# A change to a kernel

A Trainium2 kernel in raw Bass. Each change is traced through the code before it is run; then its result is given, and at the end why.

## The inputs

From the reference program:

~~~python
D_MODEL = 1024
BATCH = 1
SEQ = 256
DEPTH = 2
GRID_W = 64
CTX_LEN = 256
EPS = 1e-6
F_FLOOR = 1e-20
N_MOD = 6
HG_WIDTH = 512
HG_HEADS = 4
HG_DIM = HG_WIDTH // HG_HEADS
CHUNK = 16
SC_WIDTH = 512
SC_HALF = SC_WIDTH // 2
CONV_W = 3
IN_COLS = 5 * HG_WIDTH + 3 * SC_WIDTH
SPLITS = tuple(HG_WIDTH * i for i in range(1, 6)) + (5 * HG_WIDTH + SC_WIDTH, 5 * HG_WIDTH + 2 * SC_WIDTH)
PEER_HEADS = 8
PEER_QDIM = 256
PEER_HALF = PEER_QDIM // 2
N_KEYS = 128
N_EXPERTS = N_KEYS * N_KEYS
PEER_TOPK = 16
PEER_BLOCK = 128
DEPTH_2 = 4
N_MIXERS = 3
N_META = 16
NORM_EPS = 1e-6
FOX_HEADS = 16
FOX_HEAD_DIM = D_MODEL // FOX_HEADS
FOX_Q_BLOCK = 128
FOX_IN = 4 * D_MODEL + FOX_HEADS
GLA_HEADS = 4
GLA_DK = D_MODEL // 2 // GLA_HEADS
GLA_DV = D_MODEL // GLA_HEADS
GLA_GATE_RANK = 16
GLA_GATE_NORMALIZER = 16.0
GLA_CHUNK = 64
GLA_QK = GLA_HEADS * GLA_DK
GLA_V = GLA_HEADS * GLA_DV
GLA_IN = 2 * GLA_QK + 2 * GLA_V + GLA_GATE_RANK
GDN_HEADS = 8
GDN_DK = 128
GDN_DV = 128
def setup_inputs(seed=0):
    out = dict(first_inputs(seed))
    for name, value in second_inputs(seed + 1).items():
        if name != "x":
            out[name + "_2"] = value
    return out
def setup_inputs(seed=0):
    import zlib
    import numpy as np
    out = dict(_drawn_inputs(seed))
    spreads = {}
    factors = {'ctx': 2.673,
     'c_ctx': 3.692,
     'fox_q_gain_2': 8.0,
     'fox_k_gain_2': 8.0,
     'gla_o_gain_2': 4.93,
     'gdn_o_gain_2': 7.38}
    for name, (base, spread) in spreads.items():
        noise = np.random.default_rng([zlib.crc32(name.encode()), seed]).standard_normal(out[name].shape)
        drawn = base * np.exp(spread * noise) if base else spread * noise
        out[name] = __import__('jax').numpy.asarray(drawn.astype(out[name].dtype))
    for name, factor in factors.items():
        out[name] = (out[name] * factor).astype(out[name].dtype)
    return out
~~~

## The kernel

This version passes the check below. Parts that the changes do not touch are left out, as marked.

~~~python
import numpy as np
from collections import namedtuple
from contextlib import ExitStack, contextmanager
from itertools import chain
import concourse.bass as bass
from concourse import mybir
from concourse.alu_op_type import AluOpType as ALU
F32 = mybir.dt.float32
F32R = mybir.dt.float32r
I32 = mybir.dt.int32
U32 = mybir.dt.uint32
ACT = mybir.ActivationFunctionType
AX = mybir.AxisListType.X
P = 128
D = 1024
KD = D // P
EPS = 1e-6
SEQ = 256
TWO = 2 * SEQ
DEPTH = 2
HG_HEADS = 4
# ... lines 22 to 28 left out
T2 = META + SEQ
# ... lines 30 to 33 left out
D_FF = 2816
KF = D_FF // P
# ... lines 36 to 87 left out
class Program:
    def __init__(self, nc):
        self.nc, self.stages, self.used, self.done, self.signals = nc, 0, 0, 0, []
@contextmanager
def stage(k, name, signals, carried=(), pool_computes=False):
    k.stages += 1
    sems = [k.nc.alloc_semaphore(f"{name}_{s}_{k.stages}") for s in signals.split()]
    settle(k, 2)
    k.signals.append(sems + list(carried))
    with k.nc.Block(no_gpsimd_drain=not pool_computes) as block:
        yield block, namedtuple("Signals", signals)(*sems)
def settle(k, kept):
    old = k.signals.pop(0) if len(k.signals) >= kept else []
# ... lines 101 to 104 left out
def sbuf(k, es, name, shape, dtype=F32):
    k.stages += 1
    return es.enter_context(k.nc.sbuf_tensor(f"{name}_{k.stages}", shape, dtype))
# ... lines 108 to 119 left out
def plan_weights(a):
    units = []
    def chunks(w, order):
        for c in order:
            units.append((w[c], w.shape[-1]))
    for l in range(DEPTH):
        chunks(a.w_in[l], (*range(4, 12), *range(4), *range(12, 32)))
# ... lines 127 to 129 left out
        chunks(a.w_out[l], range(8))
        chunks(a.peer_wq[l], range(16))
    for i in range(4):
# ... lines 133 to 135 left out
        chunks(extra[j], range(extra.shape[1]))
        chunks(w_in[j], range(w_in.shape[1]))
        chunks(w_out[j], range(8))
        gate_up = a.w_gate_up_2[i]
        for c in range(KF):
            chunks(gate_up, (c, KF + c))
        for c in range(KD):
            for k0 in range(0, KF, KD):
                n = min(KD, KF - k0) * P
# ... lines 145 to 150 left out
class Norm:
    signals = "squares added sum logged root scaled shifted"
    def __init__(self, k, x, T, gain, shift, out, scaled=False):
        self.k, self.x, self.T, self.gain, self.shift, self.out, self.scaled = k, x, T, gain, shift, out, scaled
    def place(self, es):
        k, T = self.k, self.T
        self.sq = self.out
        self.total = sbuf(k, es, "total", [P, T])
        self.rstd = self.total
        self.bank = k.bank[BANKS - 1][:, 0:T]
    def done(self, s):
        return s.scaled if self.shift is None else s.shifted
# ... lines 163 to 172 left out
    def act_shift(self, act, s, c):
        if self.shift is not None:
# ... lines 175 to 183 left out
    def dve_add(self, dve, s):
        for c in range(1, KD):
# ... lines 186 to 188 left out
            dve.tensor_tensor(self.total[:, :], self.sq[:, 0, :] if c == 1 else self.total[:, :], self.sq[:, c, :],
                              ALU.add).then_inc(s.added, 1)
    def dve_scale(self, dve, s, c):
        if c == 0:
            dve.wait_ge(s.root, 1)
        if self.shift is not None:
            last = dve.tensor_tensor(self.out[:, c, :], self.x[:, c, :], self.rstd[:, :], ALU.mult)
        else:
            for t0, n, g in self.gain(c):
                last = dve.scalar_tensor_tensor(out=self.out[:, c, t0:t0 + n], in0=self.x[:, c, t0:t0 + n], scalar=g,
                                                in1=self.rstd[:, t0:t0 + n], op0=ALU.mult, op1=ALU.mult)
        last.then_inc(s.scaled, 1)
def rms_norm(k, name, x, T, gain, out, sp_side):
    norm = Norm(k, x, T, gain, None, out)
    with ExitStack() as es, stage(k, name, norm.signals + " loaded") as (block, s):
        norm.place(es)
        @block.sync
        def _(sp):
            sp_side(sp, s)
        @block.scalar
        def _(act):
            norm.act_squares(act, s)
            norm.act_root(act, s)
        @block.tensor
        def _(pe):
            norm.pe_sum(pe, s)
        @block.vector
        def _(dve):
            norm.dve_add(dve, s)
            for c in range(KD):
                norm.dve_scale(dve, s, c)
LAG = 4
SIDE_BANKS = (BANKS - 2, BANKS - 1)
class Steps:
    def __init__(self, program):
        self.program = program
        self.need = next(program, None)
    def run(self, evicted, most=2):
        for _ in range(most):
            if self.need is not None and self.need <= evicted:
                self.need = next(self.program, None)
    def finish(self):
        while self.need is not None:
            self.need = next(self.program, None)
def nothing(eng, s):
    return iter(())
def open_weights(k, es):
    k.w_high, k.w_low = (sbuf(k, es, n, [P, SPLIT, D], F32R) for n in ("w_high", "w_low"))
    k.fresh = k.made = k.used
# ... lines 238 to 244 stand in the diff
    made_from, k.made = k.made, min(len(k.units), k.used + (SPLIT - 1 if ahead else 0))
    made_to = k.made
# ... lines 247 to 252 stand in the diff
        unit_of += [(c, j) for j in range(o[0])]
        last_unit.append(len(unit_of) - 1)
    evictions, gone, evicted = [], 0, []
    for u in range(n_units):
        here = []
        while gone < len(outs) and last_unit[gone] <= u and len(here) < 2 and (gain is None or u >= LAG):
            here.append(gone)
            gone += 1
        evictions.append(here)
        evicted.append(gone)
    evictions[-1] += range(gone, len(outs))
    before = lambda u: evicted[u - 1] if u > 0 else 0
    def width(u):
        return k.units[u][1]
    with ExitStack() as es, stage(k, name, "x_high x_low took squares added sum logged root scaled shifted " + signals,
                                  pool_computes=pool_computes) as (block, s):
        if split_x is None:
            high, low = (sbuf(k, es, n, [P, KT, T], F32R) for n in ("x_high", "x_low"))
        else:
            high, low = split_x
        if gain is not None:
            sq = k.H[:, :, 0:T]
            total = sbuf(k, es, "total", [P, T])
            total_bank = k.bank[SIDE_BANKS[1]][:, 0:T]
        rooted = norm is not None and not norm.scaled
        together = 3 if norm is not None else 1
        if rooted:
            norm.place(es)
        @block.sync
        def _(sp):
            if sp_side is not None:
                sp_side(sp, s)
            for u in range(made_from, made_to - ring_kept):
                sp.wait_ge(k.low_made, count(u))
                load_unit(k, sp, u + RING)
            if sp_end is not None:
                sp_end(sp, s)
        if pool_side is not None:
            @block.gpsimd
            def _(pool):
                pool_side(pool, s)
        @block.tensor
        def _(pe):
            steps = None
            if rooted:
                fill(k, pe, 16, 0)
                norm.pe_sum(pe, s)
                fill(k, pe, 14, 0)
            elif norm is not None:
                fill(k, pe, 10, 0)
            elif split_x is None:
                fill(k, pe, 4, 0)
            for u, (c, j) in enumerate(unit_of):
                n, m, t0, nt = outs[c]
                if j == 0 and c >= outs_banks:
                    pe.wait_ge(s.took, c - outs_banks + 1)
                pe.wait_ge(k.low_made, count(first + u))
                slot = (first + u) % SPLIT
                if 0 < u < together:
                    continue
                if u == 0 and together > 1:
                    for v in range(1, together):
                        pe.wait_ge(k.low_made, count(first + v))
                    for t in range(KD):
                        pe.wait_ge(s.x_low, t + 1)
                        ends = []
                        for v in range(together):
                            slot = (first + v) % SPLIT
                            for n_pass, (w, xx) in enumerate(((k.w_high, high), (k.w_high, low), (k.w_low, high))):
                                last = pe.matmul(k.bank[v][0:m, 0:nt], w[:, slot, t * m:(t + 1) * m], xx[:, t, t0:t0 + nt],
                                                 start=(t == 0 and n_pass == 0), stop=(t == KD - 1 and n_pass == 2))
                            ends.append(last)
# ... lines 325 to 338 stand in the diff
                    pe.matmul(total_bank, k.ones, total[:, :], start=True, stop=True).then_inc(s.sum, 1)
                if u == lag:
                    if gain is not None or rooted:
                        pe.wait_ge(s.logged, 1)
                    steps = Steps(pe_side(pe, s))
                if u > lag:
                    steps.run(before(u))
            if steps is not None:
                steps.finish()
            pe.wait_ge(s.took, len(outs) - 2)
            fill(k, pe, tail, (len(outs) - 3) % outs_banks)
        @block.scalar
        def _(act):
            made = made_from
            def make(end):
                nonlocal made
                while made < min(made_to, end):
                    act.wait_ge(k.landed[made % RING], 16 * (made // RING + 1))
                    if made - SPLIT >= fresh:
                        act.wait_ge(k.unit_done, count(made - SPLIT))
                    act.copy(k.w_high[:, made % SPLIT, 0:width(made)], k.ring[:, made % RING, 0:width(made)]).then_inc(k.high_made, 1)
                    made += 1
            if rooted:
                norm.act_squares(act, s)
            make(first + together)
            if rooted:
                norm.act_root(act, s)
            if split_x is None:
                for t in range(KT):
                    if norm is not None:
                        norm.act_shift(act, s, t)
                        act.wait_ge(norm.done(s), t + 1)
                    if gain is None:
                        act.copy(high[:, t, :], x[:, t, :]).then_inc(s.x_high, 1)
                    else:
                        act.mul(high[:, t, :], x[:, t, :], gain[:, t:t + 1]).then_inc(s.x_high, 1)
            make(first + SPLIT)
            if gain is not None:
                for c in range(KD):
                    act.activation(sq[:, c, :], x[:, c, :], ACT.Square).then_inc(s.squares, 1)
            steps = Steps(act_side(act, s))
            for u in range(n_units):
                make(first + u + SPLIT)
                if gain is not None and u == 2:
                    act.wait_ge(s.sum, 1)
# ... lines 384 to 388 left out
            if tables:
                load_tables(act)
        @block.vector
        def _(dve):
            made = made_from
            def make(end):
                nonlocal made
                while made < min(made_to, end):
                    dve.wait_ge(k.high_made, count(made))
                    n = width(made)
                    dve.tensor_tensor(k.w_low[:, made % SPLIT, 0:n], k.ring[:, made % RING, 0:n],
                                      k.w_high[:, made % SPLIT, 0:n].bitcast(F32), ALU.subtract).then_inc(k.low_made, 1)
# ... lines 401 to 406 left out
            if split_x is None:
                for t in range(KT):
                    if rooted and t + 1 < KT:
                        norm.dve_scale(dve, s, t + 1)
                    dve.wait_ge(s.x_high, t + 1)
                    if gain is None:
                        dve.tensor_tensor(low[:, t, :], x[:, t, :], high[:, t, :].bitcast(F32), ALU.subtract).then_inc(s.x_low, 1)
                    else:
                        dve.scalar_tensor_tensor(out=low[:, t, :], in0=x[:, t, :], scalar=gain[:, t:t + 1], in1=high[:, t, :].bitcast(F32),
                                                 op0=ALU.mult, op1=ALU.subtract).then_inc(s.x_low, 1)
            make(first + SPLIT)
            if gain is not None:
                for c in range(1, KD):
# ... lines 420 to 422 left out
                    dve.tensor_tensor(total[:, :], sq[:, 0, :] if c == 1 else total[:, :], sq[:, c, :], ALU.add).then_inc(s.added, 1)
            steps = Steps(dve_side(dve, s))
            for u in range(n_units):
                make(first + u + SPLIT)
                for c in evictions[u]:
                    dve.wait_ge(k.unit_done, count(first + last_unit[c]))
                    if gain is None:
                        evict(dve, c, k.bank[c % outs_banks], s).then_inc(s.took, 1)
                    else:
                        if c == 0:
                            dve.wait_ge(s.root, 1)
                        evict(dve, c, k.bank[c % outs_banks], s, total).then_inc(s.took, 1)
                steps.run(before(u), dve_steps)
            steps.finish()
def copy(k, eng, out, in_):
    if eng is k.nc.scalar:
        return eng.copy(out, in_)
    return eng.tensor_copy(out, in_)
def transpose_chunks(k, name, jobs):
    groups = [jobs[i:i + 4] for i in range(0, len(jobs), 4)]
    with stage(k, name, "turned act_took dve_took") as (block, s):
        @block.tensor
        def _(pe):
            for g, group in enumerate(groups):
                if g >= BANKS:
                    pe.wait_ge((s.act_took, s.dve_took)[g % 2], (g - BANKS) // 2 + 1)
                for i, (out, in_) in enumerate(group):
                    m, n = in_.shape
                    last = pe.transpose(k.bank[g % BANKS][0:n, i * P:i * P + m], in_, k.ident[0:m, 0:m])
                last.then_inc(s.turned, 1)
        def take(eng, mine, took):
            for g, group in enumerate(groups):
                if g % 2 == mine:
                    eng.wait_ge(s.turned, g + 1)
                    for i, (out, in_) in enumerate(group):
                        m, n = in_.shape
# ... lines 459 to 468 left out
def opening(k, a, norm):
    n_groups = MOD_FIRST // 4
    slots = " ".join(f"landed{n}" for n in range(MOD_FIRST))
    with ExitStack() as es, stage(k, "open", slots + " small const tables tokens cleared done took turned biased multiplied order exps subs folded "
                                  + norm.signals) as (block, s):
# ... lines 474 to 483 left out
        def _(sp):
# ... lines 485 to 491 left out
            for dst, src in ((k.both[:, :, :], a.both), (k.fox_b[:, :], a.fox_b), (k.gdn_ab[:, :], a.gdn_ab)):
                sp.dma_start(dst, src).then_inc(s.tables, 16)
# ... lines 494 to 497 left out
            sp.wait_ge(s.tables, 16 * 3)
# ... lines 499 to 539 left out
        def _(dve):
            order = Order(dve, s.order)
            lb = k.small("lb_logits").rearrange("p (l n) -> p l n", l=DEPTH)
            def take(g):
                dve.wait_ge(s.turned, g + 1)
                bias = k.small("b_mod")[:, 4 * g:4 * g + 4].unsqueeze(2).broadcast_to([P, 4, 2])
                dve.tensor_tensor(k.mods[:, 0, 4 * g:4 * g + 4, :], k.bank[4 + g % 2][:, 0:8].rearrange("p (c q) -> p c q", q=2),
                                  bias, ALU.add).then_inc(s.biased, 1)
# ... lines 548 to 556 left out
            order(dve.tensor_tensor(total[:, :], e[:, 0, :], e[:, 1, :], ALU.add))
# ... lines 558 to 560 left out
            order(dve.tensor_tensor(total[:, :], e[:, 0, :], e[:, 1, :], ALU.add))
            order(dve.tensor_tensor(k.lower[:, 0, :], e[:, 0, :], e[:, 0, :], ALU.subtract))
            order(dve.tensor_tensor(k.lower[:, 1, :], total[:, :], e[:, 0, :], ALU.subtract))
            order(dve.tensor_scalar(k.upper[:, :, :], k.lower[:, :, :], -1.0, 1.0, ALU.mult, ALU.add))
            dve.wait_ge(s.const, 16)
            dve.tensor_reduce(k.fold[:, :], k.ident.rearrange("p (four c) -> p c four", four=4), AX, ALU.add).then_inc(s.folded, 1)
# ... lines 567 to 573 left out
def gain_of(k, dve, l, n):
    scale0, name = ((8, "norm1_g"), (32, "norm2_g"))[n]
    gain = k.small(name)[:, l * KD:(l + 1) * KD].unsqueeze(2).broadcast_to([P, KD, 2])
    dve.scalar_tensor_tensor(out=k.gain[:, l, n, :, :], in0=k.mods[:, l, scale0:scale0 + KD, :], scalar=1.0, in1=gain, op0=ALU.add, op1=ALU.mult)
class Modulation:
    bank = (BANKS - 2, BANKS - 1)
# ... lines 580 to 607 left out
        bank = k.bank[self.bank[half]]
# ... lines 609 to 632 left out
    def dve_bias(self, dve):
# ... lines 634 to 638 left out
        for half, own, m in ((0, 0, MOD_FIRST), (1, self.half - 1, DEPTH * 48 - 1)):
            dve.tensor_tensor(mods[:, m, :], self.turned(half)[:, 0, own, :], bias[:, m:m + 1].broadcast_to([P, 2]), ALU.add)
# ... lines 641 to 643 left out
            last = dve.tensor_tensor(part, self.turned(half)[:, :, o0:o0 + self.half - 1, :], by, ALU.add)
# ... lines 645 to 652 left out
class HgrnSide:
    signals = "turned side_took sig gated fed logs order summed"
    def __init__(self, k, l, values, z, sums, low, gate):
        self.k, self.l, self.values, self.z, self.sums, self.low, self.gate = k, l, values, z, sums, low, gate
# ... lines 657 to 666 left out
    def act(self, act, s):
        k, l, z, sums, low = self.k, self.l, self.z, self.sums, self.low
        def gates(n):
# ... lines 670 to 674 left out
            act.activation(sums[:, n, :], sums[:, n, :], ACT.Identity, scale=upper, bias=lower).then_inc(s.gated, 1)
            act.mul(z[:, n, :], z[:, n, :], upper)
        def logs(n):
            act.wait_ge(s.fed, n + 1)
            act.activation(low[:, n, :], low[:, n, :], ACT.Ln, scale=2.0 ** 60)
# ... lines 680 to 708 left out
    def dve(self, dve, s):
        k, sums, low = self.k, self.sums, self.low
# ... lines 711 to 713 left out
        def feed(n):
            dve.wait_ge(s.gated, n + 1)
            dve.tensor_scalar(low[:, n, :], sums[:, n, :], 1e-20, 2.0 ** -60, ALU.max, ALU.min)
            dve.tensor_scalar(sums[:, n, :], sums[:, n, :], 2.0 ** -60, None, ALU.max).then_inc(s.fed, 1)
        def scan(n, cols):
            return dve.tensor_tensor_scan(sums[:, n, cols], one, low[:, n, cols], 0.0, ALU.mult, ALU.add)
        def begin(n):
            dve.wait_ge(s.logs, n + 1)
            order(dve.tensor_tensor(low[:, n, :], sums[:, n, :], low[:, n, :], ALU.add))
            return scan(n, first)
        def end(n):
            last = scan(n, second)
            if n >= HG_HEADS:
                order(last)
                order(dve.tensor_copy(k.back_total[:, n - HG_HEADS:n - HG_HEADS + 1], sums[:, n, TWO - 1:TWO]))
                order(dve.tensor_tensor(sums[:, n, :], low[:, n, :], sums[:, n, :], ALU.subtract))
# ... lines 730 to 743 left out
def hgrn_attention(k, q, key, bc, att, mod=None):
# ... lines 745 to 754 left out
    with ExitStack() as es, stage(k, "attend", "logged keyed minused neighbours apart decayed scaled scored copied took") as (block, s):
# ... lines 756 to 759 left out
        shape = lambda m: [P, HG_HEADS, SEQ // (2 * m), m]
# ... lines 761 to 767 left out
        def far_apart(eng, m, d):
            far = 1 - d
            return eng.tensor_tensor(halves(grow(m), m, far), halves(bc[:, d, :, :], m, far), middle(d, m).broadcast_to(shape(m)), ALU.subtract)
        def near_apart(eng, m, d):
            return eng.tensor_tensor(halves(kh(m), m, d), middle(d, m).broadcast_to(shape(m)), halves(bk[:, d, :, :], m, d), ALU.subtract)
# ... lines 773 to 827 left out
        def _(dve):
# ... lines 829 to 855 left out
            dve.tensor_tensor(kh(0), key[:, 0, :, :], key[:, 1, :, :], ALU.add).then_inc(s.scaled, 1)
# ... lines 857 to 897 left out
def hgrn_outputs(k, s0, q, gate, key, bc, att, from_state, out, conv, mod=None):
    share = mod.share(4 if from_state else 2) if mod else ()
    early, late = (share[:2], share[2:]) if from_state else (share[:0], share)
    with ExitStack() as es, stage(k, "outputs", "grown fed mixed squares sums logged root order conv", pool_computes=True) as (block, s):
# ... lines 902 to 975 left out
def hgrn_states(k, s0, key, bc, mod=None, conv=None):
    share = mod.share(4) if mod else ()
    early, late = share[:2], share[2:]
    with ExitStack() as es, stage(k, "states", "grown fed turned took summed conv", pool_computes=True) as (block, s):
# ... lines 980 to 1026 left out
class ShortConv:
# ... lines 1028 to 1033 left out
    def run(self, pool, s):
# ... lines 1035 to 1040 left out
        for tap in (0, 2):
            order(pool.tensor_tensor(product[:, :, :], u[:, :, :], weights(tap), ALU.mult))
            for c in (slice(0, 2), slice(2, 4)):
# ... lines 1044 to 1050 left out
                last = pool.tensor_tensor(yy[:, :, :, dst], yy[:, :, :, dst], pp[:, :, :, src], ALU.add)
# ... lines 1052 to 1056 left out
def residual_project(k, name, x, gate, seqs):
    t0, t1 = seqs[0] * SEQ, (seqs[-1] + 1) * SEQ
    def evict(dve, c, bank, s):
        for q in seqs:
            half = slice(q * SEQ, (q + 1) * SEQ)
            last = dve.scalar_tensor_tensor(out=k.X[:, c, half], in0=bank[:, q * SEQ - t0:(q + 1) * SEQ - t0],
                                            scalar=gate[:, c, q:q + 1], in1=k.X[:, c, half], op0=ALU.mult, op1=ALU.add)
        return last
    stream(k, name, [(1, P, 0, t1 - t0)] * KD, x[:, :, t0:t1], evict, tables=True)
def token_mixer_1(k, l, norm):
    with ExitStack() as es:
# ... lines 1068 to 1070 left out
        outs = [(1, P, 0, TWO)] * 12 + [(1, P, SEQ, SEQ) if last_layer else (1, P, 0, TWO)] * 20
        with ExitStack() as inner:
            values = sbuf(k, inner, "values", [P, HG_HEADS, TWO])
            open_weights(k, inner)
            def evict(dve, c, bank, s):
                t0, n = outs[c][2:]
                at = c if c < 8 else c - 4
                return dve.tensor_copy(values[:, c - 8, :] if c in range(8, 12) else proj[:, at, t0:t0 + n], bank[:, 0:n])
            gate = lambda c: proj[:, 12 + c, outs[16 + c][2]:TWO]
            side = HgrnSide(k, l, values, proj[:, 0:8, :], H, proj[:, 20:28, :], gate)
            stream(k, "w_in", outs, H[:, :, :], evict, norm=norm, ahead=False, tables=True, signals=side.signals,
                   pe_side=side.pe, act_side=side.act, dve_side=side.dve)
# ... lines 1083 to 1128 left out
class Choice:
# ... lines 1130 to 1158 left out
    def choose(self, dve, s, g):
# ... lines 1160 to 1165 left out
        for kind in range(2):
            if kind == 0:
                sets = list(zip(values, pair(best), pair(where)))
            else:
# ... lines 1170 to 1172 left out
                dve.tensor_tensor(cand[:, :, :], best[:, 0, :].unsqueeze(2).broadcast_to(full),
                                  best[:, 1, :].unsqueeze(1).broadcast_to(full), ALU.add).then_inc(s.step, 1)
# ... lines 1175 to 1177 left out
            for low in (0, 8):
                part8 = slice(low, low + 8)
# ... lines 1180 to 1191 left out
                if low == 0:
# ... lines 1193 to 1222 left out
        for half in range(2):
            last = dve.tensor_reduce(index[:, half, :], hot[:, half, :, :], AX, ALU.add)
# ... lines 1225 to 1228 left out
        dve.scalar_tensor_tensor(out=self.expert[:, i % 2, h * TOPK:(h + 1) * TOPK], in0=index[:, 0, :], scalar=float(N_KEYS),
                                 in1=index[:, 1, :], op0=ALU.mult, op1=ALU.add).then_inc(s.chosen, 1)
def peer(k, a, l, tiles, norm):
    H = k.H
    with ExitStack() as es:
        T0, T = tiles[0] * P, len(tiles) * P
        qr = sbuf(k, es, "qr", [P, 2 * PEER_HEADS, T])
        choice = Choice(k, es)
        early = EarlyRows(k, es, l, 3 if len(tiles) > 2 else SLOTS - 2)
        with ExitStack() as inner:
# ... lines 1239 to 1249 left out
            def act_side(act, s):
# ... lines 1251 to 1256 left out
            def dve_side(dve, s):
# ... lines 1258 to 1267 left out
            stream(k, "peer_wq", [(1, P, 0, T)] * (2 * PEER_HEADS), H[:, :, T0:T0 + T],
                   lambda dve, c, bank, s: dve.tensor_copy(qr[:, c, :], bank[:, 0:T]), norm=norm, ahead=False,
                   signals="keys scored scores step spread chosen grown", pe_side=pe_side, act_side=act_side, dve_side=dve_side, sp_side=sp_side,
                   pool_side=pool_side, lag=LAG - 1, dve_steps=4 if len(tiles) > 2 else 3, ring_kept=RING)
        hT = sbuf(k, es, "hT", [P, len(tiles), D])
        peer_experts(k, a, l, tiles, qr, hT, choice, early)
def peer_experts(k, a, l, tiles, qr, hT, choice, early):
# ... lines 1275 to 1280 left out
    with ExitStack() as es, stage(k, "experts", slots + " hturned hrows scored took step chosen spread grown weights dotted "
# ... lines 1282 to 1315 left out
        def _(pool):
            for n in range(E, N):
# ... lines 1318 to 1322 left out
                if last_user(n) is not None:
# ... lines 1324 to 1430 left out
        def _(dve):
# ... lines 1432 to 1439 left out
            def add_out(i):
# ... lines 1441 to 1443 left out
                for c in range(KD):
                    last = dve.scalar_tensor_tensor(out=k.X[:, c, cols], in0=k.bank[6 + c // 4][:, (c % 4) * P:(c % 4 + 1) * P],
                                                    scalar=k.mods[:, l, 40 + c, t // 2:t // 2 + 1], in1=k.X[:, c, cols],
                                                    op0=ALU.mult, op1=ALU.add)
                last.then_inc(s.added, 1)
            for n in range(N):
# ... lines 1450 to 1460 left out
                dve.tensor_tensor_reduce(junk[:, n % 2, :], slot(n)[:, 0:D], hT[:, i, :], 1.0, 0.0, ALU.mult, ALU.add,
# ... lines 1462 to 1470 left out
    gain = both_ways(lambda c: k.gain[:, l, 0, c, :])
# ... lines 1472 to 1477 left out
    gain = both_ways(lambda c: k.gain[:, l, 1, c, :])
# ... lines 1479 to 1484 left out
def project_residual_2(k, name, x, n_units=1, split_x=None, t0=0, out=None):
    T = T2 - t0
    def sp_end(sp, s):
        for c in range(KD):
            sp.wait_ge(s.took, c + 1)
            sp.dma_start(out[:, c, :], k.Y[:, c, t0:T2]).then_inc(k.stored, 16)
        sp.wait_ge(k.stored, 16 * KD)
    stream(k, name, [(n_units, P, 0, T)] * KD, x,
           lambda dve, c, bank, s: dve.tensor_tensor(k.Y[:, c, t0:T2], bank[:, 0:T], k.Y[:, c, t0:T2], ALU.add),
           split_x=split_x, tables=True, sp_end=None if out is None else sp_end)
def turn_values(k, values, v, at, job):
    bank = lambda c: k.bank[SIDE_BANKS[(job + c) % 2]]
# ... lines 1497 to 1505 left out
    def act_side(act, s):
# ... lines 1507 to 1512 left out
    return pe_side, act_side
def head_norms(k, name, sets, ones, width, mean=True, gated=None):
    chunks = [(x, c) for x, _ in sets for c in range(KD)]
    with ExitStack() as es, stage(k, name, "squares summed logged root normed") as (block, s):
        sq = sbuf(k, es, "sq", [P, len(chunks), T2])
        rstd = sbuf(k, es, "rstd", [P, len(chunks), T2])
        @block.scalar
        def _(act):
            load_tables(act)
            for n, (x, c) in enumerate(chunks):
                act.activation(sq[:, n, :], x[:, c, :], ACT.Square).then_inc(s.squares, 1)
            for n in range(len(chunks)):
# ... lines 1525 to 1527 left out
            for n in range(0, len(chunks), 2):
# ... lines 1529 to 1531 left out
        def _(pe):
            for n in range(len(chunks)):
# ... lines 1534 to 1537 left out
            pe.wait_ge(s.logged, len(chunks) - BANKS + 1)
            fill(k, pe, 20, 0)
        @block.vector
        def _(dve):
            for n in range(0, len(chunks), 2):
                dve.wait_ge(s.root, n // 2 + 1)
                x, c = chunks[n]
                dve.scalar_tensor_tensor(out=x[:, c:c + 2, :], in0=x[:, c:c + 2, :], scalar=sets[n // KD][1], in1=rstd[:, n:n + 2, :],
                                         op0=ALU.mult, op1=ALU.mult).then_inc(s.normed, 1)
            if gated is not None:
                out, gate = gated
                dve.wait_ge(s.normed, len(chunks) // 2)
                dve.tensor_tensor(out, sets[0][0], gate, ALU.mult)
def fox(k, a, j, gain):
    H = k.H
    with ExitStack() as es:
# ... lines 1554 to 1558 left out
        with ExitStack() as inner:
# ... lines 1560 to 1568 left out
            def evict(dve, c, bank, s, root):
# ... lines 1570 to 1581 left out
            def act_side(act, s):
# ... lines 1583 to 1609 left out
            def dve_side(dve, s):
# ... lines 1611 to 1614 left out
                order(dve.tensor_scalar(f[:, 0, :], f[:, 0, :], k.fox_b[:, j:j + 1], None, ALU.add))
# ... lines 1616 to 1620 left out
                order(dve.tensor_tensor_scan(f[:, 1, :], k.ones[0:FOX_HEADS, 0:1].broadcast_to([FOX_HEADS, T2]), f[:, 0, :], 0.0, ALU.mult, ALU.add))
# ... lines 1622 to 1626 left out
            stream(k, "fox_in", [(1, FOX_HEADS, 0, T2)] + [(1, P, 0, T2)] * 32, k.Y[:, :, :], evict, gain=gain, tables=True, tail=10,
                   signals="order absd expd lned head_squares head_summed head_root normed side_took turned",
                   pe_side=pe_side, act_side=act_side, dve_side=dve_side)
        fox_attention(k, q, kk, v, gate, f)
    t0 = META if j == 1 else 0
    project_residual_2(k, "fox_out", H[:, :, t0:T2], t0=t0)
def fox_attention(k, q, kk, v, gate, f):
# ... lines 1634 to 1640 left out
    with ExitStack() as es, stage(k, "attention", "cleared ends_high ends_low high low rows scored lowest exped rcp normed turned copied mixed gated", pool_computes=True) as (block, s):
# ... lines 1642 to 1671 left out
        def score(pe, n):
# ... lines 1673 to 1675 left out
            if kind == "last":
                bank = score_bank(n, 0)
                pe.wait_ge(s.low, 4 * (h + 1))
# ... lines 1679 to 1705 left out
        def mix(pe, n):
# ... lines 1707 to 1710 left out
            if pair >= 2:
                pe.wait_ge(s.gated, pair - 1)
# ... lines 1713 to 1739 left out
        def _(dve):
            def make_low(c):
                for x, high, low in ((q, q_high, q_low), (kk, k_high, k_low)):
                    dve.wait_ge(s.high, 2 * c + (1 if x is q else 2))
                    n = low.shape[2]
                    dve.tensor_tensor(low[:, c, :], x[:, c, 0:n], high[:, c, :].bitcast(F32), ALU.subtract).then_inc(s.low, 1)
            dve.wait_ge(s.cleared, 4)
            for j in range(4):
                dve.wait_ge(s.ends_high, j + 1)
                own, chunks, cols = end_of(j)
                dve.tensor_tensor(end_low[own, chunks, cols], q[own, chunks, 2 * P:T2], end_high[own, chunks, cols].bitcast(F32),
# ... lines 1751 to 1757 left out
            for n in range(NS + 3):
                if n < NS:
# ... lines 1760 to 1763 left out
                    for r in range(rows_of[n]):
                        for i, (cols, mask) in enumerate(parts(n)):
                            if mask is None:
# ... lines 1767 to 1769 left out
                            last = dve.tensor_tensor_reduce(pr[:, b, r, cols], score_bank(n, r)[:, cols], allowed, 1.0, -NEG, ALU.add, ALU.min,
# ... lines 1771 to 1785 left out
                if n >= 3 and steps[n - 3][0] == "pair":
                    pair = steps[n - 3][1]
                    dve.wait_ge(s.mixed, pair + 1)
                    dve.tensor_tensor(H[:, pair, 0:T2], mix_bank(pair)[:, 0:T2], gate[:, pair, :], ALU.mult).then_inc(s.gated, 1)
        @block.scalar
        def _(act):
            def make_high(c):
                act.copy(q_high[:, c, :], q[:, c, 0:2 * P]).then_inc(s.high, 1)
                act.copy(k_high[:, c, :], kk[:, c, :]).then_inc(s.high, 1)
            act.wait_ge(s.cleared, 4)
            for j in range(4):
                own, chunks, cols = end_of(j)
                act.copy(end_high[own, chunks, cols], q[own, chunks, 2 * P:T2]).then_inc(s.ends_high, 1)
# ... lines 1799 to 1830 left out
def gla(k, a, gain):
    H = k.H
    NH = 4
    with ExitStack() as es:
# ... lines 1835 to 1838 left out
        low = sbuf(k, es, "low", [16, T2])
# ... lines 1840 to 1843 left out
        with ExitStack() as inner:
# ... lines 1845 to 1849 left out
            def evict(dve, c, bank, s, root):
                if c == 0:
                    return dve.tensor_tensor(low[:, :], bank[0:16, 0:T2], root[0:16, :], ALU.mult)
# ... lines 1853 to 1860 left out
            def pe_side(pe, s):
                for h in range(NH):
# ... lines 1863 to 1866 left out
                    pe.matmul(side_bank(h), alpha[:, h * P:(h + 1) * P], low[:, :], start=True, stop=True).then_inc(s.made, 1)
# ... lines 1868 to 1870 left out
            def dve_side(dve, s):
                order = Order(dve, s.order)
                bias = k.small("gla_b_alpha_2")
                for h in range(NH):
                    yield 3 + h
                    dve.wait_ge(s.made, h + 1)
                    dve.tensor_scalar(z[:, h, :], side_bank(h), bias[:, h:h + 1], None, ALU.add).then_inc(s.biased, 1)
# ... lines 1878 to 1888 left out
                for h in range(NH):
                    yield 14 + h
                    last = dve.tensor_tensor_scan(b[:, h, :], one, z[:, h, :], 0.0, ALU.mult, ALU.add)
                order(last)
            def act_side(act, s):
# ... lines 1894 to 1904 left out
            stream(k, "gla_in", [(1, 16, 0, T2)] + [(1, P, 0, T2)] * 24, k.Y[:, :, :], evict, gain=gain, tables=True, tail=10,
                   signals="made biased order ready expd lned side_took turned",
                   pe_side=pe_side, act_side=act_side, dve_side=dve_side, pool_side=pool_side, pool_computes=True)
# ... lines 1908 to 1949 left out
    project_residual_2(k, "gla_out", H[:, :, 0:T2])
def gla_attention(k, q, kk, b, att):
# ... lines 1952 to 1954 left out
    with ExitStack() as es, stage(k, "gla_attend", "apart decayed scaled scored took order", pool_computes=True) as (block, s):
# ... lines 1956 to 2050 left out
def gdn(k, a, gain):
    H = k.H
    NH = GDN_HEADS
    with ExitStack() as es:
# ... lines 2055 to 2057 left out
        with ExitStack() as es1:
# ... lines 2059 to 2065 left out
            def evict(dve, c, bank, s, root):
# ... lines 2067 to 2070 left out
            def dve_side(dve, s):
# ... lines 2072 to 2078 left out
                order(dve.tensor_scalar(rows[:, 0, :], rows[:, 0, :], k.gdn_ab[:, 1:2], None, ALU.add))
# ... lines 2080 to 2082 left out
                dve.scalar_tensor_tensor(out=rows[:, 0, :], in0=rows[:, 0, :], scalar=0.0, in1=tmp[:, 0, :], op0=ALU.max, op1=ALU.add)
# ... lines 2084 to 2086 left out
                for t0, n in TILES2:
                    last = dve.tensor_tensor_scan(rows[:, 2, t0:t0 + n], k.ones[0:NH, 0:1].broadcast_to([NH, n]),
                                                  rows[:, 0, t0:t0 + n], 0.0, ALU.mult, ALU.add)
                order(last)
                dve.tensor_tensor(rows[:, 3, :], rows[:, 2, :], rows[:, 1, :], ALU.add)
                for t0, n in TILES2:
                    dve.tensor_scalar(rows[:, 5, t0:t0 + n], rows[:, 2, t0:t0 + n], -1.0, rows[:, 2, t0 + n - 1:t0 + n], ALU.mult, ALU.add)
                for j in range(12):
                    yield 2 * j + 5
                    for back in (1, 2, 3):
# ... lines 2097 to 2100 left out
                        for c in (2 * j, 2 * j + 1):
                            last = dve.scalar_tensor_tensor(out=qkv[:, c, back:T2], in0=raw[:, c, 0:T2 - back], scalar=w[:, 3 - back, c:c + 1],
                                                            in1=qkv[:, c, back:T2], op0=ALU.mult, op1=ALU.add)
# ... lines 2104 to 2113 left out
            def act_side(act, s):
# ... lines 2115 to 2168 left out
            stream(k, "gdn_in", [(1, NH, 0, T2)] * 2 + [(1, P, 0, T2)] * 32, k.Y[:, :, :], evict, gain=gain, tables=True, tail=10,
                   signals="order ready expd lned tap last_tap convolved silued head_squares head_summed head_root normed side_took",
                   pe_side=pe_side, act_side=act_side, dve_side=dve_side)
# ... lines 2172 to 2183 left out
        head_norms(k, "o_norm", [(o[:, :, :], k.small("gdn_o_gain_2")[:, 0:1])], k.ones, P, gated=(H[:, :, 0:T2], gate[:, :, :]))
    project_residual_2(k, "gdn_out", H[:, :, 0:T2])
def heads4(bank, n, m):
    return bank[0:n, :].rearrange("p (h t) -> p h t", h=4)[:, :, 0:m]
def gdn_prepare(k, qkv, rows, A, U, X, XT, qg, last_decay, column, kT, vT, grow):
# ... lines 2189 to 2196 left out
    with ExitStack() as es, stage(k, "gdn_prepare", "high low cleared columns coled rowed eyes filled act_took dve_took", pool_computes=True) as (block, s):
# ... lines 2198 to 2202 left out
        took = (s.dve_took, s.act_took)
# ... lines 2204 to 2211 left out
        def _(dve):
            for n, row in enumerate((32, 96)):
                dve.wait_ge(s.high, n + 1)
                dve.tensor_tensor(sums[row:row + NH, :, :], rows[:, 2:4, :], sums[row - 32:row - 32 + NH, :, :].bitcast(F32), ALU.subtract).then_inc(s.low, 1)
# ... lines 2216 to 2239 left out
        def _(act):
            load_tables(act)
            act.wait_ge(s.cleared, 1)
            for row in (0, 64):
                act.copy(sums[row:row + NH, :, :], rows[:, 2:4, :]).then_inc(s.high, 1)
# ... lines 2245 to 2261 left out
        def _(pe):
# ... lines 2263 to 2272 left out
            pe.wait_ge(s.low, 2)
# ... lines 2274 to 2312 left out
def gdn_inverse(k, U, X, XT, Z):
# ... lines 2314 to 2327 left out
    with ExitStack() as es, stage(k, "gdn_inverse", "masks units cut_dve cut_act masked lower copied joined took turned back", pool_computes=True) as (block, s):
# ... lines 2329 to 2452 left out
        def _(dve):
            dve.tensor_tensor(mask[:, :, :], k.fwd[:, 0:TOP, 0:HALF], k.fwd[:, 0:TOP, HALF:P], ALU.add).then_inc(s.masks, 1)
            cut(dve, 0).then_inc(s.cut_dve, 1)
            dve.tensor_tensor(unit[:, :], k.ident[:, 0:HALF], k.ident[:, HALF:P], ALU.add).then_inc(s.units, 1)
# ... lines 2457 to 2482 left out
def gdn_steps(k, qkv, A, XT, qg, last_decay, column, kT, vT, gate, o, state, R, new):
    NH = GDN_HEADS
    kk = qkv[:, NH:2 * NH, :]
    with ExitStack() as es, stage(k, "gdn_steps", "took_state scaled rest solved new mixed updated kept faded out") as (block, s):
# ... lines 2487 to 2522 left out
        @block.vector
        def _(dve):
            for i, (t0, n) in enumerate(TILES2):
                if i > 0:
                    for g in range(2):
                        dve.wait_ge(s.took_state, 3 * (i - 1) + g + 1)
                        col = column[0:n, i, 2, 4 * g:4 * g + 4].unsqueeze(2).broadcast_to([n, 4, P])
                        dve.tensor_tensor(four(R, g)[0:n], heads4(k.bank[g], n, P), col, ALU.mult).then_inc(s.scaled, 1)
                    for g in range(2):
                        dve.wait_ge(s.scaled, 2 * (i - 1) + g + 1)
                        dve.tensor_tensor(four(R, g)[0:n], vT[0:n, i, 4 * g:4 * g + 4, :], four(R, g)[0:n], ALU.subtract).then_inc(s.rest, 1)
                    if i == 1:
                        dve.wait_ge(s.took_state, 3 * i)
                        dve.tensor_tensor(state[:, :, :], state[:, :, :], last_decay[:, :].unsqueeze(2).broadcast_to([P, NH, P]), ALU.mult).then_inc(s.faded, 1)
                for g in range(2):
                    dve.wait_ge(s.solved, 2 * i + g + 1)
                    dve.tensor_copy(four(new[:, i % 2], g)[0:n], heads4(k.bank[2 + g], n, P)).then_inc(s.new, 1)
                for g in range(2):
                    if i == 0:
                        dve.wait_ge(s.updated, g + 1)
                        dve.tensor_copy(four(state, g), heads4(k.bank[6 + g], P, P)).then_inc(s.kept, 1)
                    if i == 1:
                        dve.wait_ge(s.updated, 2 + g + 1)
                        dve.wait_ge(s.faded, 1)
                        dve.tensor_tensor(four(state, g), four(state, g), heads4(k.bank[6 + g], P, P), ALU.add).then_inc(s.kept, 1)
        @block.scalar
        def _(act):
            act.activation(gate[:, :, :], gate[:, :, :], ACT.Silu)
            for i, (t0, n) in enumerate(TILES2):
                for g in range(2):
                    act.wait_ge(s.mixed, 2 * i + g + 1)
                    act.copy(four(o, g)[:, :, t0:t0 + n], heads4(k.bank[4 + g], P, n)).then_inc(s.out, 1)
def swiglu(k, gain, t0=0, out=None):
    T = T2 - t0
    with ExitStack() as es:
        high, low = (sbuf(k, es, n, [P, KF, T], F32R) for n in ("hidden_high", "hidden_low"))
        gate = sbuf(k, es, "gate", [P, 3, T])
        up = sbuf(k, es, "up", [P, 2, T])
        hidden = sbuf(k, es, "hidden", [P, 3, T])
        def join(dve, j, s):
            dve.wait_ge(s.gated, j + 1)
            dve.wait_ge(s.took, 2 * j + 2)
            dve.tensor_tensor(hidden[:, j % 3, :], gate[:, j % 3, :], up[:, j % 2, :], ALU.mult).then_inc(s.hidden, 1)
        def make_low(dve, j, s):
            dve.wait_ge(s.high, j + 1)
# ... lines 2568 to 2573 stand in the diff
                return dve.tensor_tensor(gate[:, j % 3, :], bank[:, 0:T], root[:, :], ALU.mult)
            if j >= 2:
                make_low(dve, j - 2, s)
            return dve.tensor_tensor(up[:, j % 2, :], bank[:, 0:T], root[:, :], ALU.mult)
        def dve_side(dve, s):
            yield 2 * KF
            join(dve, KF - 1, s)
            for j in (KF - 2, KF - 1):
# ... lines 2582 to 2597 stand in the diff
        sp.dma_start(k.alpha[:, :], a.gla_w_alpha2_2[0]).then_inc(s.loaded, 16)
        sp.wait_ge(s.loaded, 32)
    g = k.small("final_g")
    rms_norm(k, "final", k.X[:, :, SEQ:TWO], SEQ, lambda c: [(0, SEQ, g[:, c:c + 1])], k.Y[:, :, META:T2], sp_side)
def second_block(k, a, out):
    gain = lambda name, i: k.small(name)[:, i * KD:(i + 1) * KD]
    for i in range(4):
        before = gain("norm_mix_2", i)
        (lambda: fox(k, a, i // 3, before), lambda: gla(k, a, before), lambda: gdn(k, a, before))[i % 3]()
        if i < 3:
            swiglu(k, gain("norm_ffn_2", i))
        else:
            swiglu(k, gain("norm_ffn_2", i), META, out)
def build(nc, a, out):
    k = Program(nc)
    with ExitStack() as es:
        k.small_sb = sbuf(k, es, "small", [P, N_SMALL])
        k.const_sb = sbuf(k, es, "const", [P, N_CONST])
        k.both = sbuf(k, es, "both", [P, LEVELS + 1, P], I32)
        k.fox_b = sbuf(k, es, "fox_b", [FOX_HEADS, 2])
        k.gdn_ab = sbuf(k, es, "gdn_ab", [GDN_HEADS, 2])
        k.X = sbuf(k, es, "X", [P, KD, TWO])
        k.H = sbuf(k, es, "H", [P, KD, TWO])
        k.ring = sbuf(k, es, "ring", [P, RING, D])
        k.mods = sbuf(k, es, "mods", [P, DEPTH, 48, 2])
        k.gain = sbuf(k, es, "gain", [P, DEPTH, 2, KD, 2])
        k.lower = sbuf(k, es, "lower", [P, DEPTH, 8])
        k.upper = sbuf(k, es, "upper", [P, DEPTH, 8])
        k.back_total = sbuf(k, es, "back_total", [P, HG_HEADS])
        k.qgain = sbuf(k, es, "qgain", [P, 1])
        few = sbuf(k, es, "few", [P, 3])
        k.eps, k.one, k.tiny = few[:, 0:1], few[:, 1:2], few[:, 2:3]
        k.bank = [es.enter_context(nc.psum_tensor(f"bank{i}", [P, 512], F32)) for i in range(BANKS)]
        k.small = lambda name: k.small_sb[:, SMALL[name][0]:SMALL[name][0] + SMALL[name][1]]
        k.const = lambda name: k.const_sb[:, CONST[name][0]:CONST[name][0] + CONST[name][1]]
        k.ident, k.ones, k.ones64, k.causal = (k.const(n) for n in ("ident", "ones", "ones64", "causal"))
        k.fwd = k.const("fwd").rearrange("p (l n) -> p l n", l=LEVELS)
        k.landed = [nc.alloc_semaphore(f"landed{i}") for i in range(RING)]
        k.unit_done = nc.alloc_semaphore("unit_done")
        k.high_made = nc.alloc_semaphore("high_made")
        k.low_made = nc.alloc_semaphore("low_made")
        k.stored = nc.alloc_semaphore("stored")
        k.units = plan_weights(a)
        k.mod_multiplied = nc.alloc_semaphore("mod_multiplied")
        k.mod_took = nc.alloc_semaphore("mod_took")
# ... lines 2643 to 2655 left out
        k.Y = sbuf(k, es, "Y", [P, KD, T2])
# ... lines 2657 to 2662 left out
def features(v):
    return np.asarray(v).reshape(-1, P).T
def weights(w, cols=None):
    w = np.asarray(w)
    *lead, K, N = w.shape
# ... lines 2668 to 2670 left out
def narrow(w):
    w = np.asarray(w)
    *lead, K, n = w.shape
    d = len(lead)
    return np.ascontiguousarray(w.reshape(*lead, K // P, P, n).transpose(*range(d), d + 1, d, d + 2).reshape(*lead, P, K // P * n))
def lay_out(i):
# ... lines 2677 to 2686 left out
    A["fox_b"] = np.ascontiguousarray(i["fox_b_f_2"].T)
    A["gdn_ab"] = np.ascontiguousarray(np.concatenate([i["gdn_a_log_2"], i["gdn_dt_bias_2"]]).T)
    fm = lambda x: np.ascontiguousarray(x.T.reshape(KD, P, -1).transpose(1, 0, 2))
# ... lines 2690 to 2703 left out
def declare(nc, A):
    aps = {n: nc.dram_tensor(f"in_{n}", v.shape, mybir.dt.from_np(v.dtype), kind="ExternalInput").ap() for n, v in A.items()}
# ... lines 2706 to 2718 left out
~~~

## The check

Each version is built for the chip and then run in the instruction-level simulator with its race detector on. The run must end, and the outputs must be finite and agree with the reference within bounds. A version can fail by a data race, a semaphore race, a deadlock, NaN or inf, wrong values, a read of memory that it has not written, or a refusal by the build. The simulator fills memory that was never written with NaN and refuses most reads of bytes that still belong to an earlier tile.

## Change 1, to the kernel above

~~~diff
--- before.py
+++ after.py
@@ -238,7 +238,7 @@
     k.base = k.used - k.done
 def stream(k, name, outs, x, evict, signals="", gain=None, norm=None, split_x=None, ahead=True, tables=False,
            pe_side=nothing, act_side=nothing, dve_side=nothing, tail=3, pool_side=None, sp_side=None, sp_end=None,
-           lag=LAG, dve_steps=2, ring_kept=0, pool_computes=False):
+           lag=LAG, dve_steps=2, ring_kept=0, pool_computes=False, then=None):
     first, n_units = k.used, sum(o[0] for o in outs)
     k.used += n_units
     k.done += n_units
@@ -247,6 +247,7 @@
     fresh, base = k.fresh, k.base
     count = lambda u: u - base + 1
     KT, T = x.shape[1], x.shape[2]
+    turning = len(outs) if then is None else then[0]
     outs_banks = BANKS - len(SIDE_BANKS)
     unit_of, last_unit = [], []
     for c, o in enumerate(outs):
@@ -325,14 +326,18 @@
                     for end in ends:
                         end.then_inc(k.unit_done, 1)
                     continue
-                for i in range(min(KD, KT - j * KD)):
+                x_hi, x_lo = (high, low) if c < turning else then[1]
+                chunks = x_hi.shape[1]
+                for i in range(min(KD, chunks - j * KD)):
                     t = j * KD + i
                     if u == 0 and split_x is None:
                         pe.wait_ge(s.x_low, t + 1)
+                    if c == turning:
+                        then[2](pe, s, t)
                     cols = slice(i * m, (i + 1) * m)
-                    for n_pass, (w, xx) in enumerate(((k.w_high, high), (k.w_high, low), (k.w_low, high))):
+                    for n_pass, (w, xx) in enumerate(((k.w_high, x_hi), (k.w_high, x_lo), (k.w_low, x_hi))):
                         last = pe.matmul(k.bank[c % outs_banks][0:m, 0:nt], w[:, slot, cols], xx[:, t, t0:t0 + nt],
-                                         start=(t == 0 and n_pass == 0), stop=(t == KT - 1 and n_pass == 2))
+                                         start=(t == 0 and n_pass == 0), stop=(t == chunks - 1 and n_pass == 2))
                 last.then_inc(k.unit_done, 1)
                 if gain is not None and u == 2:
                     pe.wait_ge(s.added, KD - 1)
@@ -2568,6 +2573,9 @@
             dve.tensor_tensor(low[:, j, :], hidden[:, j % 3, :], high[:, j, :].bitcast(F32), ALU.subtract).then_inc(s.low, 1)
         def evict(dve, c, bank, s, root):
             j = c // 2
+            if j >= KF:
+                y = k.Y[:, c - 2 * KF, t0:T2]
+                return dve.tensor_tensor(y, bank[:, 0:T], y, ALU.add)
             if c % 2 == 0:
                 if j >= 1:
                     join(dve, j - 1, s)
@@ -2582,16 +2590,23 @@
                 make_low(dve, j, s)
         def act_side(act, s):
             for j in range(KF + 1):
-                yield 2 * j + 1
+                yield min(2 * j + 1, 2 * KF)
                 if j < KF:
                     act.wait_ge(s.took, 2 * j + 1)
                     act.activation(gate[:, j % 3, :], gate[:, j % 3, :], ACT.Silu).then_inc(s.gated, 1)
                 if j >= 1:
                     act.wait_ge(s.hidden, j)
                     act.copy(high[:, j - 1, :], hidden[:, (j - 1) % 3, :]).then_inc(s.high, 1)
-        stream(k, "gate_up", [(1, P, 0, T)] * (2 * KF), k.Y[:, :, t0:T2], evict, signals="gated hidden high low", gain=gain, tail=10,
-               act_side=act_side, dve_side=dve_side)
-        project_residual_2(k, "down", high[:, :, :], 3, split_x=(high, low), t0=t0, out=out)
+        def wait_hidden(pe, s, i):
+            pe.wait_ge(s.low, i + 1)
+        def sp_end(sp, s):
+            for c in range(KD):
+                sp.wait_ge(s.took, 2 * KF + c + 1)
+                sp.dma_start(out[:, c, :], k.Y[:, c, t0:T2]).then_inc(k.stored, 16)
+            sp.wait_ge(k.stored, 16 * KD)
+        stream(k, "feed_forward", [(1, P, 0, T)] * (2 * KF) + [(3, P, 0, T)] * KD, k.Y[:, :, t0:T2], evict,
+               signals="gated hidden high low", gain=gain, tables=True, act_side=act_side, dve_side=dve_side,
+               sp_end=None if out is None else sp_end, then=(2 * KF, (high, low), wait_hidden))
 def join_blocks(k, a):
     def sp_side(sp, s):
         sp.dma_start(k.Y[:, :, 0:META], a.meta).then_inc(s.loaded, 16)
~~~

### Trace

1. Hunks in order.
   - `stream` gains `then=None`.
   - `turning` is `len(outs)` or `then[0]`.
   - The PE loop picks `x_hi, x_lo`, takes `chunks` from their dim 1, and calls `then[2](pe, s, t)` when `c == turning`. The `stop` flag uses `chunks`.
   - `evict` in `swiglu` gains a branch for `j >= KF`, which adds a bank into `k.Y`.
   - `act_side` yields at most `2 * KF`.
   - The two streams become one, "feed_forward", with 44 outs of one unit and 8 outs of three. It has `tables=True`, tail 3, `sp_end`, and waits on `s.low` through `wait_hidden`.

2. Units. n_units = 44 + 24 = 68. `plan_weights` lists `gate_up` as pairs (c, KF + c), then, for each c in range(8), k0 = 0, 8, 16 with n = 8, 8, 6 chunks. `unit_of` gives (44,0) at u=44, (44,1) at 45, (44,2) at 46, and (51,2) at 67. In the PE loop `min(KD, chunks - j*KD)` with chunks 22 gives 8, 8, 6, so t runs 0..21. The last unit is 768 wide and is read in columns 0:768. Weights and loop agree.

3. Flags. For c < 44, `chunks` is 8 and start/stop fall at t = 0 and t = 7. For c >= 44, start falls only at t=0, pass 0, and stop at t = 21, pass 2. The three units of one output accumulate in bank c % 6, and no other output starts a group in that bank between them. Other callers have `then` None, so c never reaches `turning`, and `chunks` equals their KT.

4. Do the banks stay free of overlap? c=44 uses bank 2. `pe.wait_ge(s.took, c - outs_banks + 1)` is took >= 39, so out 38 (bank 2) has been evicted. c=51 uses bank 3 and waits for 46, out 45 (bank 3). DVE waits for `unit_done` of `last_unit[c]`, for c=44 unit 46, before reading. The norm's sum stays in bank 7. At the tail, took >= 50 covers outs 0..49, and the fill goes to bank 49 % 6 = 1, which is out 49's. Outs 50 and 51 are in banks 2 and 3.

5. DVE eviction schedule with LAG 4: u=4 takes 0,1; u=5 takes 2,3; u=6 takes 4,5; u=7 takes 6,7; then one per unit, so u=42 takes 42 and u=43 takes 43. `evicted[42]` = 43 and `evicted[43]` = 44. u=44 and u=45 take none, u=46 takes 44, u=49 takes 45, and u=67 takes 51.

6. Can PE at unit 44 wait for ever on `s.low`? Output 44 needs low 1..22. Evicting c=43 (j=21) runs `make_low(19)`, so low is 20 there. The last two come from `dve_side`, which yielded 44. At u=44 `before(44)` is `evicted[43]` = 44, so `steps.run` does `join(21)`, `make_low(20)`, `make_low(21)`. That runs at the end of trip 44, before any eviction of a down output.

7. Is anything in DVE trip 44 ahead of it held by PE unit 44? `make(first + 44 + SPLIT)` ends with unit 43+SPLIT, whose ACT copy waits on `unit_done` of unit 43. Unit 43 is a gate_up unit and needs no `s.low`. Ring loads need only `low_made` of earlier units. So this is satisfied.

8. ACT. j=21 needs 43 and becomes due at u=43: it waits took 43 (out 42, DVE trip 42), applies Silu, gated becomes 22, then hidden 21 comes from `join(20)` made on evicting c=42, and it copies high chunk 20. j=22 yields min(45, 44) = 44, so it is due at u=44 and waits hidden 22, which `join(21)` gives. `join(21)` waits gated 22 and took 44, both met. `make_low(21)` waits high 22, given by ACT's j=22.
   The old yield of 45 would have been a problem, since took passes 44 only after the down units; the min removes it. The per-unit call of `act_side` sits in lines 384 to 388, which are left out; the `Steps` interface and the DVE twin are visible, but that call is not.

9. Trips 45 and 46. ACT's `make` at u=45 waits for `unit_done` of unit 44, which needs low 8, and DVE's `make` waits for that ACT copy through `high_made`. At u=46 they need unit 45 and low 16. All 22 were issued by the end of trip 44. At the end, made reaches at most used + SPLIT - 2, which waits for unit 66. No cycle forms.

10. Does PE see the hidden halves complete? `hidden_high` is written by ACT with `s.high`. DVE waits for `high >= j + 1` and writes low with `s.low`. PE's `s.low >= t + 1` before the first matmul on chunk t covers both. For c > 44 the PE has already waited for 22. The increments of `s.low` come from DVE alone in order of j: 0..19, 20, 21.

11. Slots of three: `join(21)` writes hidden slot 0, formerly chunk 18. `make_low(18)` ran on evicting c=41 after waiting high 19, so the ACT reader is finished. No new user of `gate` or `up` appears, because the down branch returns before `j >= 2`.

12. New in this stage: `evict` writes `k.Y` while `x` is `k.Y[:, :, t0:T2]`. Readers of x are ACT's `mul` (x_high, waited by DVE), ACT's Square, and DVE itself. DVE waits `s.root` at c == 0; root follows the sum, which follows the additions of all squares on PE's `added` wait. The waits in front of the additions are in omitted lines, but ACT issues the Squares before the root on its FIFO queue, and root completes after them. The first write to Y is at trip 46. PE reads only the split copies. Closed by `dve.wait_ge(s.root, 1)`.

13. The operands: one PSUM input, one SBUF input, output SBUF fp32 in place with identical patterns; legal. `bank[:, 0:T]` is 272 or 256 columns. The `root` factor is not applied to the down output, which is right, since hidden has it already in gate and up.

14. `sp_end`: took >= 45+c is the increment for out 44+c, so Y chunk c is complete when the DMA reads it. Took is incremented only by DVE in order. `stored` is waited for only at its full 128, and no partial count is used. Y columns t0:T2 match the previous output shape.

15. Space: the x halves and total were already live beside hidden_high, hidden_low, gate, up and hidden in the old gate_up stage, so the peak does not grow. H as `sq` is not used by the down part. Signal names do not collide with the prefix. `load_tables` now ends this stage, after all Silus; it reads no new data. One stage fewer changes which old semaphores `settle` clears, with block ends between stages either way.

16. Forecast: nothing found fails. The riskiest places are PE's wait for `s.low` at unit 44, closed by `dve_side` and `act_side` both becoming due at 44, and the write into Y, closed by the root wait. The version should pass, with a small doubt over the hidden ACT loop lines.

Verdict before the run: it passes the check (chance of passing: 91 in 100).

### Result

The version passed the check. It also gave the right result on a Trainium2 chip.

## Why change 1 passed

A near version deadlocked:

~~~text
DeadlockException: Deadlock detected!
simulate(): machine quiescent with 25 timeline(s) still parked — deadlock:
  core 0 I-25389: parked on SemWait { wait: SyncWait { sync_type: semaphore, id: 108, ant_name: Some("low_made"), wait_mode: sem_ge_imm, wait_value: Some(201), wait_reg: None }, receive_overhead_ns: 0 }
  core 0 I-26678: parked on SemWait { wait: SyncWait { sync_type: semaphore, id: 136, ant_name: Some("feed_forward_low_205"), wait_mode: sem_ge_imm, wait_value: Some(22), wait_reg: None }, receive_overhead_ns: 29 }
[cut]
~~~

From that version to this one:

~~~diff
--- before.py
+++ after.py
@@ -2591,5 +2591,5 @@
         def act_side(act, s):
             for j in range(KF + 1):
-                yield 2 * j + 1
+                yield min(2 * j + 1, 2 * KF)
                 if j < KF:
                     act.wait_ge(s.took, 2 * j + 1)
~~~

The easiest place to break is the hand-over from the gate and up outputs to the down outputs inside one stream. Unit 46, the last of output 44, needs hidden chunks 16 to 21, so `then[2](pe, s, t)` ends at `pe.wait_ge(s.low, i + 1)` with 22. The chain behind it is `join(21)`, which gives hidden 22, then ACT's last copy, which gives high 22, then `make_low(21)`. None of these may wait for an eviction beyond output 43.

The line that keeps this right is `yield min(2 * j + 1, 2 * KF)`. At j = 22 it asks for 44 evictions, which are done before trip 44. In the near version, `yield 2 * j + 1` asks for 45. The 45th eviction is output 44's and needs unit 46, so it needs low 22, which needs that same ACT step.

The message shows one link of the cycle: one instruction is parked on `feed_forward_low_205` at 22. DVE likely stands in `make_low(21)` on high 22, though that entry is not printed. The wait on `low_made` at 201 is likely a consequence, because DVE, stuck there, makes no more low weight halves.

The rule, that a step may not require an eviction that depends on its own result, comes from the code, and the printed wait on low 22 agrees with it.

The trace in hindsight. The forecast was right. Step 8 decided it, together with steps 5 and 6: evicted[43] = 44, low is 20 after output 43, and the last two come in trip 44. Step 8 also named the old yield of 45 as the problem, which the near version's run bears out. 

Step 8 rested on left-out lines for the per-unit call of `act_side`. Step 12 did so for the waits before the additions, step 2 for how the down units are appended, and step 15 for `settle`. The passing run settles these doubts for this version in the simulator, and the separate chip run gave the right result.

To carry over. When two streams are merged so that later outputs consume what side steps make from earlier ones, check that every side step on that chain becomes due on evictions of the earlier outputs alone, the last trip of its loop included.
